# A change to a kernel

A Trainium2 kernel in Tile. Each change is traced through the code before it is run; then its result is given, and at the end why.

## The reference

~~~python
import numpy as np
def setup_inputs():
    return {
        "x": np.random.randn(8192, 8192).astype(np.float32),
    }
def reference(x: np.ndarray) -> np.ndarray:
    return np.std(x, axis=1)
import numpy as _np_drawn
_drawn = setup_inputs
def setup_inputs():
    _np_drawn.random.seed(6380020)
    return _drawn()
~~~

## The kernel

This version passes the check below.

~~~python
from contextlib import ExitStack
import concourse.bass as bass
import concourse.tile as tile
from concourse import bass_utils, mybir
from concourse._compat import with_exitstack
FP32 = mybir.dt.float32
ACTF = mybir.ActivationFunctionType
ALU = mybir.AluOpType
@with_exitstack
def kernel_body(
    ctx: ExitStack,
    tc: tile.TileContext,
    x: bass.AP,
    out: bass.AP,
):
    ctx.enter_context(tc.tile_critical())
    std_kernel(ctx, tc.nc, x, out)
def std_kernel(ctx, nc, x, out):
    P = nc.NUM_PARTITIONS
    R, C = x.shape
    N = float(C)
    F = nc.vector.BN_STATS_FMAX
    SD = nc.vector.BN_STATS_DIM
    AX = mybir.AxisListType.X
    TR = 4
    G = (R // P - TR) // 2
    B0 = 2 * (G - 1)
    T0 = 2 * G * P
    xg = x[0:T0, :].rearrange("(g p j) m -> g p (j m)", g=G, p=P, j=2)
    xt_rows = x[T0:R, :].rearrange("(t p) m -> t p m", p=P)
    out_g = out[0:T0].rearrange("(g q) -> g q", q=2 * P)
    out_t = out[T0:R].rearrange("(t p) -> t p", p=P)
    out_l = out[T0:T0 + P].rearrange("(b i) -> b i", b=4)
    ACT_ROW = 3072
    N_D = float(C - ACT_ROW)
    H = C // 2
    pieces = [(3072, 768), (1536, 1024), (1024, 0), (1024, 512), (512, 0), (512, 0), (512, 0)]
    def sb(name, shape, dt=FP32):
        return ctx.enter_context(nc.sbuf_tensor(name, shape, dt))[:]
    def sem(name):
        return ctx.enter_context(nc.semaphore(name))
    NBUF = 3
    buf = [sb(f"x{i}", [P, 2 * C]) for i in range(NBUF)]
    dump = sb("dump", [P, C], mybir.dt.uint8)
    s_all = sb("s_all", [P, 2 * G + TR])
    q_all = sb("q_all", [P, 2 * G + TR])
    half = sb("half", [P, 2])
    agg = sb("agg", [P, 2 * G + TR - 1 - B0, 2])
    ident = sb("ident", [P, P])
    cinv = sb("cinv", [P, 1])
    nd = sb("nd", [P, 1])
    vN = sb("vN", [P, 2 * G])
    m2 = sb("m2", [P, 2 * G])
    u = sb("u", [P, TR])
    w = sb("w", [P, TR])
    t3 = sb("t3", [P, TR - 1])
    warm = sb("warm", [P, 1])
    fin = sb("fin", [P, 33])
    tr = sb("tr", [P, 32])
    std_l = sb("std_l", [P, 32])
    std_t = sb("std_t", [TR - 1, P])
    std_g = sb("std_g", [G, P, 2])
    n_act = sum(1 for _, a in pieces if a)
    n_bn = sum(-(-(n - a) // F) for n, a in pieces)
    tri = sb("tri", [P, 3 * n_act + n_bn * SD])
    q_p = sb("q_p", [P, n_act])
    m_p = sb("m_p", [P, n_act])
    bns = [sb(f"bn{i}", [P, (C - ACT_ROW) // F * SD]) for i in range(2)]
    ps_t = ctx.enter_context(nc.psum_tensor("ps_t", [TR - 1, P], FP32))[:]
    ps_g = ctx.enter_context(nc.psum_tensor("ps_g", [G, 2, P], FP32))[:]
    class Line:
        def __init__(self, eng, name):
            self.eng, self.sem, self.n = eng, sem(name), 0
        def did(self, ins):
            ins.then_inc(self.sem, 1)
            self.n += 1
            return self.n
        def need(self, line, n):
            self.eng.wait_ge(line.sem, n)
    V = Line(nc.vector, "v")
    A = Line(nc.scalar, "a")
    Q = Line(nc.gpsimd, "q")
    T = Line(nc.tensor, "t")
    free, token, row_done, squared = sem("free"), sem("token"), sem("row_done"), sem("squared")
    lane = [sem(f"lane{i}") for i in range(NBUF)]
    NT = 4 + len(pieces)
    tail = [sem(f"tail{i}") for i in range(NT)]
    done_g, done_t, done_l = sem("done_g"), sem("done_t"), sem("done_l")
    def landed(g):
        return lane[g % NBUF], 16 * (g // NBUF + 1)
    xl, xa, xb = (buf[k % NBUF] for k in (G - 1, G, G + 1))
    for eng in (nc.vector, nc.scalar):
        eng.addr_align(128, offset=0, max_nops=0)
    for g in range(G):
        if g >= NBUF:
            nc.sync.wait_ge(free, g - NBUF + 1)
        nc.sync.dma_start(out=buf[g % NBUF], in_=xg[g]).then_inc(lane[g % NBUF], 16)
    nc.sync.wait_ge(free, G - NBUF + 1)
    for i, t in enumerate((1, 2)):
        nc.sync.dma_start(out=xa[:, i * C:(i + 1) * C], in_=xt_rows[t]).then_inc(tail[i], 16)
    nc.sync.wait_ge(free, G - NBUF + 2)
    for h in range(2):
        nc.sync.dma_start(out=xb[:, h * H:(h + 1) * H],
                          in_=xt_rows[3][:, h * H:(h + 1) * H]).then_inc(tail[2 + h], 16)
    c0 = 0
    for i, (n, _) in enumerate(pieces):
        nc.sync.dma_start(out=xb[:, C + c0:C + c0 + n],
                          in_=xt_rows[0][:, c0:c0 + n]).then_inc(tail[4 + i], 16)
        c0 += n
    def q_op(op, *args, **kw):
        Q.need(Q, Q.n)
        return Q.did(op(*args, **kw))
    q_warm = Q.did(nc.gpsimd.memset(warm, 1.0))
    Q.did(nc.gpsimd.memset(ident, 1.0))
    q_op(nc.gpsimd.affine_select, out=ident, in_=ident, compare_op=ALU.is_equal,
                   fill=0.0, base=0, pattern=[[-1, P]], channel_multiplier=1)
    Q.did(nc.gpsimd.memset(cinv, 1.0 / N))
    Q.did(nc.gpsimd.memset(nd, N_D))
    for j, a in enumerate(a for _, a in pieces if a):
        Q.did(nc.gpsimd.memset(tri[:, 3 * j:3 * j + 1], float(a)))
    Q.did(nc.gpsimd.memset(fin, 0.0))
    v_group = []
    for g in range(G - 1):
        nc.vector.wait_ge(*landed(g))
        v_group.append(V.did(nc.vector.reduce_sum(
            out=s_all[:, 2 * g:2 * g + 2],
            in_=buf[g % NBUF].rearrange("p (j m) -> p j m", j=2), axis=AX)))
    def squash(src, n, func, acc, scale=1.0):
        A.need(A, A.n)
        return nc.scalar.activation(out=dump[:, 0:n], in_=src, func=func, scale=scale, accum_out=acc)
    LOOPS = (G - 1) // NBUF
    A.need(Q, q_warm)
    A.did(nc.scalar.activation(out=warm, in_=warm, func=ACTF.Sqrt))
    with nc.scalar.Fori(0, LOOPS * 2 * NBUF, 2 * NBUF) as col:
        for b in range(NBUF):
            nc.scalar.wait_ge(token, 1)
            nc.scalar.nop().then_inc(token, -1)
            for j in range(2):
                squash(buf[b][:, j * C:(j + 1) * C], C, ACTF.Square,
                       q_all[:, bass.ds(col + (2 * b + j), 1)]).then_inc(row_done, 1)
                nc.scalar.wait_ge(row_done, 1)
                nc.scalar.nop().then_inc(row_done, -1)
            nc.scalar.nop().then_inc(squared, 1)
    a_group = {}
    for g in range(LOOPS * NBUF, G - 1):
        nc.scalar.wait_ge(*landed(g))
        for j in range(2):
            a_group[g] = A.did(squash(buf[g % NBUF][:, j * C:(j + 1) * C], C, ACTF.Square,
                                      q_all[:, 2 * g + j:2 * g + j + 1]))
    a_groups = A.n
    for g in range(G - 1):
        if g < LOOPS * NBUF:
            nc.tensor.wait_ge(*landed(g))
            nc.tensor.nop().then_inc(token, 1)
        T.need(V, v_group[g])
        if g in a_group:
            T.need(A, a_group[g])
        else:
            nc.tensor.wait_ge(squared, g + 1)
        nc.tensor.nop().then_inc(free, 1)
    def bn_cols(bn, k, src):
        n = src.shape[1]
        for d0 in range(0, n, F):
            V.did(nc.vector.bn_stats(out=bn[:, k * SD:(k + 1) * SD], in_=src[:, d0:min(n, d0 + F)]))
            k += 1
        return k
    def aggregated(out_ap, bn):
        V.need(V, V.n)
        return V.did(nc.vector.bn_aggr(out=out_ap, in_=bn))
    def shared(r, parts):
        bn = bns[r % 2]
        k = 0
        for i, (src, arrived) in enumerate(parts):
            a = ACT_ROW // len(parts)
            qa, sa = (q_all[:, r:r + 1], s_all[:, r:r + 1]) if i == 0 else (half[:, 1:2], half[:, 0:1])
            nc.scalar.wait_ge(*arrived)
            A.did(squash(src[:, 0:a], a, ACTF.Square, qa))
            A.did(squash(src[:, 0:a], a, ACTF.Copy, sa))
            nc.vector.wait_ge(*arrived)
            k = bn_cols(bn, k, src[:, a:src.shape[1]])
        aggregated(agg[:, r - B0, :], bn)
    def joined(out_ap, r0, r1):
        n = r1 - r0
        ndb = nd.to_broadcast((P, n))
        cb = cinv.to_broadcast((P, n))
        dm, dv = agg[:, r0 - B0:r1 - B0, 0], agg[:, r0 - B0:r1 - B0, 1]
        u_, w_ = u[:, 0:n], w[:, 0:n]
        q_op(nc.gpsimd.tensor_mul, u_, dm, dm)
        q_op(nc.gpsimd.tensor_add, u_, u_, dv)
        q_op(nc.gpsimd.tensor_mul, u_, u_, ndb)
        q_op(nc.gpsimd.tensor_add, u_, u_, q_all[:, r0:r1])
        q_op(nc.gpsimd.tensor_mul, w_, dm, ndb)
        q_op(nc.gpsimd.tensor_add, w_, w_, s_all[:, r0:r1])
        q_op(nc.gpsimd.tensor_mul, w_, w_, w_)
        q_op(nc.gpsimd.tensor_mul, w_, w_, cb)
        return q_op(nc.gpsimd.tensor_sub, out_ap, u_, w_)
    last = landed(G - 1)
    shared(B0, [(xl[:, 0:C], last)])
    shared(B0 + 1, [(xl[:, C:2 * C], last)])
    v_pair, a_pair = V.n, A.n
    shared(2 * G, [(xa[:, 0:C], (tail[0], 16))])
    Q.need(V, v_group[-1])
    Q.need(A, a_groups)
    q_op(nc.gpsimd.tensor_mul, m2[:, 0:B0], s_all[:, 0:B0], s_all[:, 0:B0])
    q_op(nc.gpsimd.tensor_mul, m2[:, 0:B0], m2[:, 0:B0], cinv.to_broadcast((P, B0)))
    q_op(nc.gpsimd.tensor_sub, vN[:, 0:B0], q_all[:, 0:B0], m2[:, 0:B0])
    Q.need(V, v_pair)
    Q.need(A, a_pair)
    q_groups = joined(vN[:, B0:2 * G], B0, 2 * G)
    vg = vN.rearrange("p (g j) -> p g j", j=2)
    T.need(Q, q_groups)
    for j in range(2):
        T.did(nc.tensor.transpose(ps_g[:, j, :], vg[:, :, j], ident))
    shared(2 * G + 1, [(xa[:, C:2 * C], (tail[1], 16))])
    A.need(T, T.n)
    for j in range(2):
        a_std = A.did(nc.scalar.activation(out=std_g[:, :, j], in_=ps_g[:, j, :], func=ACTF.Sqrt,
                                           scale=1.0 / N))
    nc.sync.wait_ge(A.sem, a_std)
    nc.sync.dma_start(out=out_g, in_=std_g.rearrange("g p j -> g (p j)")).then_inc(done_g, 16)
    r = 2 * G + 2
    shared(r, [(xb[:, 0:H], (tail[2], 16)), (xb[:, H:C], (tail[3], 16))])
    v_blocks, a_blocks = V.n, A.n
    c0, k, j = C, 0, 0
    for i, (n, a) in enumerate(pieces):
        src = xb[:, c0:c0 + n]
        if a:
            cnt, mean, m2v = (tri[:, 3 * j + e:3 * j + e + 1] for e in range(3))
            nc.scalar.wait_ge(tail[4 + i], 16)
            A.did(squash(src[:, 0:a], a, ACTF.Copy, mean, scale=1.0 / a))
            A.did(squash(src[:, 0:a], a, ACTF.Square, q_p[:, j:j + 1]))
            if j == 0:
                Q.need(V, v_blocks)
                Q.need(A, a_blocks)
                q_op(nc.gpsimd.tensor_add, s_all[:, r:r + 1], s_all[:, r:r + 1], half[:, 0:1])
                q_op(nc.gpsimd.tensor_add, q_all[:, r:r + 1], q_all[:, r:r + 1], half[:, 1:2])
                T.need(Q, joined(t3, 2 * G, r + 1))
                T.did(nc.tensor.transpose(ps_t, t3, ident))
            Q.need(A, A.n)
            q_op(nc.gpsimd.tensor_mul, m_p[:, j:j + 1], mean, mean)
            q_op(nc.gpsimd.tensor_mul, m_p[:, j:j + 1], m_p[:, j:j + 1], cnt)
            q_op(nc.gpsimd.tensor_sub, m2v, q_p[:, j:j + 1], m_p[:, j:j + 1])
            j += 1
        nc.vector.wait_ge(tail[4 + i], 16)
        k = bn_cols(tri[:, 3 * n_act:], k, src[:, a:n])
        c0 += n
    A.need(T, T.n)
    a_std = A.did(nc.scalar.activation(out=std_t, in_=ps_t, func=ACTF.Sqrt, scale=1.0 / N))
    nc.sync.wait_ge(A.sem, a_std)
    nc.sync.dma_start(out=out_t[1:TR], in_=std_t).then_inc(done_t, 16)
    V.need(Q, Q.n)
    aggregated(fin[:, 0:2], tri)
    V.need(V, V.n)
    v_fin = V.did(nc.vector.transpose(out=tr, in_=fin[:, 1:33]))
    A.need(V, v_fin)
    A.did(nc.scalar.activation(out=std_l, in_=tr, func=ACTF.Sqrt))
    A.need(A, A.n)
    nc.scalar.dma_start(out=out_l, in_=std_l[0:P:32, :]).then_inc(done_l, 16)
    nc.sync.wait_ge(done_g, 16)
    nc.sync.wait_ge(done_t, 16)
    nc.sync.wait_ge(done_l, 16)
_INS = ['x']
_OUTS = [((8192,), 'float32')]
def kernel(**inputs):
    import numpy as _np
    import concourse.bacc as _bacc
    import concourse.tile as _tile
    from concourse import mybir as _mybir
    from concourse.bass_utils import run_bass_kernel_spmd as _run
    nc = _bacc.Bacc("TRN2", target_bir_lowering=False, num_devices=1)
    arrays, args = {}, []
    for name in _INS:
        a = _np.ascontiguousarray(inputs[name])
        if a.dtype.kind in "iu":
            a = a.astype(_np.int64)
        arrays[f"in_{name}_dram"] = a
        args.append(nc.dram_tensor(f"in_{name}_dram", a.shape, _mybir.dt.from_np(a.dtype), kind="ExternalInput").ap())
    for i, (shape, dtype) in enumerate(_OUTS):
        dt = _mybir.dt.from_np(_np.dtype(dtype))
        args.append(nc.dram_tensor(f"out_{i}_dram", shape, dt, kind="ExternalOutput").ap())
    with _tile.TileContext(nc) as tc:
        kernel_body(tc, *args)
    r = _run(nc, [arrays], core_ids=[0])
    got = tuple(r.results[0][f"out_{i}_dram"] for i in range(len(_OUTS)))
    return got[0]
~~~

## The check

Each version is built for the chip and then run in the instruction-level simulator with its race detector on. The run must end, and the outputs must be finite and agree with the reference within bounds. A version can fail by a data race, a semaphore race, a deadlock, NaN or inf, wrong values, a read of memory that it has not written, or a refusal by the build. The simulator fills memory that was never written with NaN and refuses most reads of bytes that still belong to an earlier tile. Tile gives a tile its slot at its first write; tiles of one tag take their slots in the order in which the code first writes them, while other ready work may be reordered; a deadlock over slots is found when the kernel is built.

## Change 1, to the kernel above

~~~diff
--- before.py
+++ after.py
@@ -13,9 +13,7 @@
     x: bass.AP,
     out: bass.AP,
 ):
-    ctx.enter_context(tc.tile_critical())
-    std_kernel(ctx, tc.nc, x, out)
-def std_kernel(ctx, nc, x, out):
+    nc = tc.nc
     P = nc.NUM_PARTITIONS
     R, C = x.shape
     N = float(C)
@@ -34,12 +32,21 @@
     ACT_ROW = 3072
     N_D = float(C - ACT_ROW)
     H = C // 2
-    pieces = [(3072, 768), (1536, 1024), (1024, 0), (1024, 512), (512, 0), (512, 0), (512, 0)]
+    pieces = [(3072, 768), (1536, 1024), (1024, 0), (1024, 512), (512, 0), (512, 0), (256, 0), (256, 0)]
     def sb(name, shape, dt=FP32):
         return ctx.enter_context(nc.sbuf_tensor(name, shape, dt))[:]
     def sem(name):
-        return ctx.enter_context(nc.semaphore(name))
+        return tc.alloc_semaphore(name)
     NBUF = 3
+    def load(dst, src, s):
+        return nc.sync.dma_start(out=dst, in_=src).then_inc(s, 16)
+    lane = [sem(f"lane{i}") for i in range(NBUF)]
+    with ExitStack() as early:
+        buf0 = [early.enter_context(nc.sbuf_tensor(f"first{i}", [P, 2 * C], FP32))[:] for i in range(NBUF)]
+        first = [load(buf0[0][:16], xg[0][:16], lane[0]), load(buf0[0][16:], xg[0][16:], lane[0])]
+        first += [load(buf0[g], xg[g], lane[g]) for g in range(1, NBUF)]
+        for ins in first:
+            tc.no_tile_sem_insts.add(ins.ins.name)
     buf = [sb(f"x{i}", [P, 2 * C]) for i in range(NBUF)]
     dump = sb("dump", [P, C], mybir.dt.uint8)
     s_all = sb("s_all", [P, 2 * G + TR])
@@ -51,8 +58,7 @@
     nd = sb("nd", [P, 1])
     vN = sb("vN", [P, 2 * G])
     m2 = sb("m2", [P, 2 * G])
-    u = sb("u", [P, TR])
-    w = sb("w", [P, TR])
+    u, w, uq, wq = (sb(n, [P, TR]) for n in ("u", "w", "uq", "wq"))
     t3 = sb("t3", [P, TR - 1])
     warm = sb("warm", [P, 1])
     fin = sb("fin", [P, 33])
@@ -82,37 +88,35 @@
     Q = Line(nc.gpsimd, "q")
     T = Line(nc.tensor, "t")
     free, token, row_done, squared = sem("free"), sem("token"), sem("row_done"), sem("squared")
-    lane = [sem(f"lane{i}") for i in range(NBUF)]
     NT = 4 + len(pieces)
     tail = [sem(f"tail{i}") for i in range(NT)]
     done_g, done_t, done_l = sem("done_g"), sem("done_t"), sem("done_l")
     def landed(g):
-        return lane[g % NBUF], 16 * (g // NBUF + 1)
+        return lane[g % NBUF], 16 * (g // NBUF + 1 + (g % NBUF == 0))
     xl, xa, xb = (buf[k % NBUF] for k in (G - 1, G, G + 1))
+    tc.no_sync_barrier()
+    ctx.enter_context(tc.tile_critical(sync_engine=mybir.EngineType.Pool))
     for eng in (nc.vector, nc.scalar):
         eng.addr_align(128, offset=0, max_nops=0)
-    for g in range(G):
-        if g >= NBUF:
-            nc.sync.wait_ge(free, g - NBUF + 1)
-        nc.sync.dma_start(out=buf[g % NBUF], in_=xg[g]).then_inc(lane[g % NBUF], 16)
+    for g in range(NBUF, G):
+        nc.sync.wait_ge(free, g - NBUF + 1)
+        load(buf[g % NBUF], xg[g], lane[g % NBUF])
     nc.sync.wait_ge(free, G - NBUF + 1)
     for i, t in enumerate((1, 2)):
-        nc.sync.dma_start(out=xa[:, i * C:(i + 1) * C], in_=xt_rows[t]).then_inc(tail[i], 16)
+        load(xa[:, i * C:(i + 1) * C], xt_rows[t], tail[i])
     nc.sync.wait_ge(free, G - NBUF + 2)
     for h in range(2):
-        nc.sync.dma_start(out=xb[:, h * H:(h + 1) * H],
-                          in_=xt_rows[3][:, h * H:(h + 1) * H]).then_inc(tail[2 + h], 16)
+        load(xb[:, h * H:(h + 1) * H], xt_rows[3][:, h * H:(h + 1) * H], tail[2 + h])
     c0 = 0
     for i, (n, _) in enumerate(pieces):
-        nc.sync.dma_start(out=xb[:, C + c0:C + c0 + n],
-                          in_=xt_rows[0][:, c0:c0 + n]).then_inc(tail[4 + i], 16)
+        load(xb[:, C + c0:C + c0 + n], xt_rows[0][:, c0:c0 + n], tail[4 + i])
         c0 += n
     def q_op(op, *args, **kw):
         Q.need(Q, Q.n)
         return Q.did(op(*args, **kw))
     q_warm = Q.did(nc.gpsimd.memset(warm, 1.0))
     Q.did(nc.gpsimd.memset(ident, 1.0))
-    q_op(nc.gpsimd.affine_select, out=ident, in_=ident, compare_op=ALU.is_equal,
+    q_ident = q_op(nc.gpsimd.affine_select, out=ident, in_=ident, compare_op=ALU.is_equal,
                    fill=0.0, base=0, pattern=[[-1, P]], channel_multiplier=1)
     Q.did(nc.gpsimd.memset(cinv, 1.0 / N))
     Q.did(nc.gpsimd.memset(nd, N_D))
@@ -184,7 +188,7 @@
         ndb = nd.to_broadcast((P, n))
         cb = cinv.to_broadcast((P, n))
         dm, dv = agg[:, r0 - B0:r1 - B0, 0], agg[:, r0 - B0:r1 - B0, 1]
-        u_, w_ = u[:, 0:n], w[:, 0:n]
+        u_, w_ = uq[:, 0:n], wq[:, 0:n]
         q_op(nc.gpsimd.tensor_mul, u_, dm, dm)
         q_op(nc.gpsimd.tensor_add, u_, u_, dv)
         q_op(nc.gpsimd.tensor_mul, u_, u_, ndb)
@@ -194,21 +198,33 @@
         q_op(nc.gpsimd.tensor_mul, w_, w_, w_)
         q_op(nc.gpsimd.tensor_mul, w_, w_, cb)
         return q_op(nc.gpsimd.tensor_sub, out_ap, u_, w_)
+    def v_op(op, *args, **kw):
+        V.need(V, V.n)
+        return V.did(op(*args, **kw))
     last = landed(G - 1)
+    V.need(A, a_groups)
+    v_op(nc.vector.scalar_tensor_tensor, out=m2[:, 0:B0], in0=s_all[:, 0:B0], scalar=1.0 / N,
+         in1=s_all[:, 0:B0], op0=ALU.mult, op1=ALU.mult)
+    v_op(nc.vector.tensor_sub, vN[:, 0:B0], q_all[:, 0:B0], m2[:, 0:B0])
     shared(B0, [(xl[:, 0:C], last)])
     shared(B0 + 1, [(xl[:, C:2 * C], last)])
-    v_pair, a_pair = V.n, A.n
+    a_pair = A.n
     shared(2 * G, [(xa[:, 0:C], (tail[0], 16))])
-    Q.need(V, v_group[-1])
-    Q.need(A, a_groups)
-    q_op(nc.gpsimd.tensor_mul, m2[:, 0:B0], s_all[:, 0:B0], s_all[:, 0:B0])
-    q_op(nc.gpsimd.tensor_mul, m2[:, 0:B0], m2[:, 0:B0], cinv.to_broadcast((P, B0)))
-    q_op(nc.gpsimd.tensor_sub, vN[:, 0:B0], q_all[:, 0:B0], m2[:, 0:B0])
-    Q.need(V, v_pair)
-    Q.need(A, a_pair)
-    q_groups = joined(vN[:, B0:2 * G], B0, 2 * G)
+    V.need(A, a_pair)
+    dm, dv = agg[:, 0:2, 0], agg[:, 0:2, 1]
+    u_, w_ = u[:, 0:2], w[:, 0:2]
+    v_op(nc.vector.tensor_mul, u_, dm, dm)
+    v_op(nc.vector.tensor_add, u_, u_, dv)
+    v_op(nc.vector.scalar_tensor_tensor, out=u_, in0=u_, scalar=N_D, in1=q_all[:, B0:2 * G],
+         op0=ALU.mult, op1=ALU.add)
+    V.did(nc.vector.scalar_tensor_tensor(out=w_, in0=dm, scalar=N_D, in1=s_all[:, B0:2 * G],
+                                         op0=ALU.mult, op1=ALU.add))
+    v_op(nc.vector.scalar_tensor_tensor, out=w_, in0=w_, scalar=1.0 / N, in1=w_,
+         op0=ALU.mult, op1=ALU.mult)
+    v_groups = v_op(nc.vector.tensor_sub, vN[:, B0:2 * G], u_, w_)
     vg = vN.rearrange("p (g j) -> p g j", j=2)
-    T.need(Q, q_groups)
+    T.need(V, v_groups)
+    T.need(Q, q_ident)
     for j in range(2):
         T.did(nc.tensor.transpose(ps_g[:, j, :], vg[:, :, j], ident))
     shared(2 * G + 1, [(xa[:, C:2 * C], (tail[1], 16))])
@@ -254,8 +270,8 @@
     v_fin = V.did(nc.vector.transpose(out=tr, in_=fin[:, 1:33]))
     A.need(V, v_fin)
     A.did(nc.scalar.activation(out=std_l, in_=tr, func=ACTF.Sqrt))
-    A.need(A, A.n)
-    nc.scalar.dma_start(out=out_l, in_=std_l[0:P:32, :]).then_inc(done_l, 16)
+    nc.sync.wait_ge(A.sem, A.n)
+    nc.sync.dma_start(out=out_l, in_=std_l[0:P:32, :]).then_inc(done_l, 16)
     nc.sync.wait_ge(done_g, 16)
     nc.sync.wait_ge(done_t, 16)
     nc.sync.wait_ge(done_l, 16)
~~~

### Trace

1. The diff, hunk by hunk. Constants: P=128, C=8192, G=30, B0=58, NBUF=3, LOOPS=9.
- Hunk 1: `tile_critical()` leaves the top of the body; `nc = tc.nc`.
- Hunk 2: the last piece (512,0) becomes two (256,0); `sem` uses `tc.alloc_semaphore`; `lane` is allocated early; tensors `first0..2`, each [128, 16384] fp32, are opened in `early`, loaded by four DMAs, and closed before `x0..2` are opened.
- Hunk 3: new `uq`, `wq`, [128, 4].
- Hunk 4: `landed` adds 16 for lane 0; a barrier and the critical section start here; the load loop starts at g=3; the `affine_select` count is named `q_ident`.
- Hunk 5: `joined` uses `uq`, `wq`.
- Hunk 6: `m2` and `vN` arithmetic moves from GpSimd to VectorE; `ps_g` transposes wait on `v_groups` and `q_ident`.
- Hunk 7: the `out_l` store moves from the ACT queue to SP.

2. Lane counts. Can a wait on `lane[0]` be met early? Two DMAs add 16 each, and `landed(0)` = 16·(0+1+1) = 32. The Trainium skill's "DMA: Bandwidth & Descriptors" warns that two in-flight DMAs on one semaphore can fill a partial count; 32 is the full count of both, and nobody waits for 16. Group 3 is issued after `wait_ge(free, 1)`, which TensorE gives after group 0 is reduced and squared; `landed(3)` = 48. Middle trip: g=15 gives 16·(5+1+1) = 112, from 2+5 = 7 DMAs. g=27 gives 176 from 11 DMAs. Lane 1: g=1 gives 16, g=28 gives 160 from 10 DMAs. Lane 2: g=29 gives 160. Every threshold equals the total issued up to that group.

3. Who writes `x0`, `x1`, `x2` before their first read? The first reads are `reduce_sum(... in_=buf[g % NBUF]...)` for g=0,1,2 and `squash(buf[b][:, j * C:(j + 1) * C], ...)` in the first `Fori` trip. The loads for groups 0 to 2 are `load(buf0[0][:16], ...)`, `load(buf0[0][16:], ...)` and `load(buf0[g], xg[g], lane[g])`, whose destinations are `first0..2`. The first write to any `buf` tensor is `load(buf[0], xg[3], lane[0])`, and it sits behind `wait_ge(free, 1)`. That increment follows `T.need(V, v_group[0])`, so the read of `x0` precedes its first write on every schedule. Likewise `x1` is first written at g=4 and `x2` at g=5.

4. Does address reuse rescue it? `first0..2` take 3·65,536 = 196,608 bytes per partition, and `x0..2` the same; both sets cannot coexist, so `x0..2` must reuse the released space. The allocator's lines are not printed, so the exact offsets are not known. Two cases cover it. If `x0` lies on `first0`, its bytes were last written under the name `first0`, a tensor already closed, and the simulator refuses this read of bytes that still belong to an earlier tile. If it lies elsewhere, part of it is unwritten or belongs to another `first` tensor. In both cases the read after `lane[0] >= 32` is of memory never written as `x0`. The semaphore orders the read after the DMA, so the finding is ownership and not ordering.

5. Space, since the total is near the limit. SD=6 and F=512 are not printed and are taken from the chunk sizes. Buffers 196,608; `dump` 8,192; `s_all`, `q_all` 512; `half` 8; `agg` 40; `ident` 512; `cinv`, `nd` 8; `vN`, `m2` 480; `u`, `w`, `uq`, `wq` 64; `t3` 12; `warm` 4; `fin` 132; `tr`, `std_l` 256; `std_t` 512; `std_g` 1,024; `tri` 348; `q_p`, `m_p` 24; `bns` 480. The sum is 209,216 against about 212,992 usable, per the Trainium skill's "SBUF — State Buffer". The growth is 56 bytes before padding, which fits.

6. Pieces. 3072+1536+1024+1024+512+512+256+256 = 8192. `n_bn` = 5+1+2+1+1+1+1+1 = 13 and `bn_cols` writes k=0..12, so `tri` has 9+78 = 87 columns, all written. `NT` = 12 covers `tail[4]..tail[11]`.

7. Entry to the critical section. The bodies of `tc.alloc_semaphore`, `tc.no_tile_sem_insts`, `tc.no_sync_barrier` and `sync_engine=` are not printed, and the Trainium skill does not say what they do; nothing is concluded from them.

8. The moved `vN[:, 0:58]` work. VectorE wrote `s_all[:, 0:58]` in 29 reductions, and `v_op` waits `V.sem >= 29`. `q_all[:, 0:58]` comes from ScalarE: `a_groups` = 1+4 = 5 covers groups 27 and 28, and each loop row was awaited through `row_done` before ScalarE moved on. Can `V.need(A, 5)` block for ever? ScalarE's groups 27 and 28 need `free >= 25` and `26`, which need only reductions issued earlier on VectorE, so no cycle forms. `tensor_sub` waits for `m2` through `v_op`.

9. The pair, columns 58 and 59. `dm`, `dv` are `agg` rows 0 and 1, written by `bn_aggr`; the first `v_op` waits for all of `V.n`. `V.need(A, a_pair)` = 9 covers the four activations that write `q_all` and `s_all[:, 58:60]`. The one bare `V.did` writes `w_` for the first time and reads only `dm` and `s_all`, both complete by those waits; the next `v_op` waits for it. The values: u = (dm²+dv)·N_D + q, w = dm·N_D + s, then (w/N)·w, then u − w, matching `joined`. All operands are SBUF fp32 starting at partition 0, so the two inputs share a quadrant.

10. Waits removed from GpSimd: `v_group[-1]`, `a_groups`, `v_pair`, `a_pair`. Its remaining work is `joined(t3, 60, 63)` on `agg` rows 2 to 4, behind `Q.need(V, v_blocks)` and `Q.need(A, a_blocks)`, both later counts. `uq`, `wq` are written by `tensor_mul` before being read. TensorE formerly got `ident` through `q_groups`; `T.need(Q, q_ident)` = 3 now supplies it, and `v_groups` covers all 60 columns of `vN`.

11. The last store. `nc.sync.wait_ge(A.sem, A.n)` waits for the `Sqrt` into `std_l`, whose increment is on the activation itself. SP has issued `out_t` by then and waits for `done_l >= 16` afterwards; the order holds.

12. Weighing. Counts, space, the moved arithmetic and the stores all close on quoted lines. One fault remains, and it is certain on every schedule: the first data read of the kernel, of `x0` for group 0 by VectorE or ScalarE, touches bytes written only as `first0`. A builder refusal in the unprinted calls of step 7 would come earlier but is only possible. The forecast is that the simulator stops at that first read as a read of memory belonging to an earlier tensor.

Verdict before the run: it reads memory that it has not written, or goes out of bounds (chance of passing: 14 in 100).

### Result

The version read memory that it had not written, or went out of bounds.

~~~text
RuntimeError: Attempt to read data for sbuf tensor x0 (id: 9) accessed memory that's potentially conflicting with
  - first0 (line 45, id: 6)
~~~

## Trying a fix

Steps 3 and 4 found it: the message's `x0` (id 9) is read for group 0 while its bytes belong to `first0` (id 6, line 45). The early loads must name `x0` to `x2`, so one set of tensors has to be opened before them.

~~~diff
--- before.py
+++ after.py
@@ -42,11 +42,9 @@
         return nc.sync.dma_start(out=dst, in_=src).then_inc(s, 16)
     lane = [sem(f"lane{i}") for i in range(NBUF)]
-    with ExitStack() as early:
-        buf0 = [early.enter_context(nc.sbuf_tensor(f"first{i}", [P, 2 * C], FP32))[:] for i in range(NBUF)]
-        first = [load(buf0[0][:16], xg[0][:16], lane[0]), load(buf0[0][16:], xg[0][16:], lane[0])]
-        first += [load(buf0[g], xg[g], lane[g]) for g in range(1, NBUF)]
-        for ins in first:
-            tc.no_tile_sem_insts.add(ins.ins.name)
     buf = [sb(f"x{i}", [P, 2 * C]) for i in range(NBUF)]
+    first = [load(buf[0][:16], xg[0][:16], lane[0]), load(buf[0][16:], xg[0][16:], lane[0])]
+    first += [load(buf[g], xg[g], lane[g]) for g in range(1, NBUF)]
+    for ins in first:
+        tc.no_tile_sem_insts.add(ins.ins.name)
     dump = sb("dump", [P, C], mybir.dt.uint8)
     s_all = sb("s_all", [P, 2 * G + TR])
~~~

The four early DMAs now write all 128 partitions of `x0` and the whole of `x1` and `x2`, under the names that are read. Lane counts stay 32, 16 and 16, and peak space does not grow. The new risk is a dependency that Tile may see between these DMAs, listed in `no_tile_sem_insts`, and the critical section, since those calls are unprinted. The rest of the change closed on its counts, so a pass is likelier than not. Chance of passing: 77 in 100.

The patched version was refused by the build.

~~~text
AssertionError: I-614: dep I-57 has no proc
  line 295, in kernel: with _tile.TileContext(nc) as tc:
~~~

### A second try, on top of the first

The ownership fault no longer shows, but the first patch fell short: the run ended in the build. The message says I-614 depends on I-57, which has no proc; it prints neither instruction. I-57 is likely one of the four early loads, which `no_tile_sem_insts` names, and I-614 likely belongs to the critical section. The patch made the loads write `x0` to `x2`, the tensors read inside the section, so Tile now sees a dependency that the different names had hidden. Those loads need no wait from Tile: the `lane` waits order every read. A repair has to keep writer and reader on one name and put both inside the section. The four loads therefore become the section's first DMAs, and the exemption and `no_sync_barrier`, which served only loads outside it, go.

~~~diff
--- before.py
+++ after.py
@@ -43,8 +43,4 @@
     lane = [sem(f"lane{i}") for i in range(NBUF)]
     buf = [sb(f"x{i}", [P, 2 * C]) for i in range(NBUF)]
-    first = [load(buf[0][:16], xg[0][:16], lane[0]), load(buf[0][16:], xg[0][16:], lane[0])]
-    first += [load(buf[g], xg[g], lane[g]) for g in range(1, NBUF)]
-    for ins in first:
-        tc.no_tile_sem_insts.add(ins.ins.name)
     dump = sb("dump", [P, C], mybir.dt.uint8)
     s_all = sb("s_all", [P, 2 * G + TR])
@@ -93,6 +89,9 @@
         return lane[g % NBUF], 16 * (g // NBUF + 1 + (g % NBUF == 0))
     xl, xa, xb = (buf[k % NBUF] for k in (G - 1, G, G + 1))
-    tc.no_sync_barrier()
     ctx.enter_context(tc.tile_critical(sync_engine=mybir.EngineType.Pool))
+    load(buf[0][:16], xg[0][:16], lane[0])
+    load(buf[0][16:], xg[0][16:], lane[0])
+    for g in range(1, NBUF):
+        load(buf[g], xg[g], lane[g])
     for eng in (nc.vector, nc.scalar):
         eng.addr_align(128, offset=0, max_nops=0)
~~~

No data instruction of the kernel is left outside the critical section, so Tile has no early DMA to find without a proc. Group 0 still adds 32 to `lane[0]`, groups 1 and 2 add 16 each, and `landed` matches. Space is unchanged. The remaining risk is the end of a section with `sync_engine=` Pool, and the moved VectorE arithmetic; the waits of the latter close on paper. Chance of passing: 87 in 100.

The patched version passed the check.

The run confirms that `x0` to `x2`, loaded and read under one name inside the section, pass in the simulator; it was not run on a chip. The patch cures the fault. It gives up issuing the first loads before the section, and with it `no_tile_sem_insts` and `no_sync_barrier`. That these two "served only loads outside it" is likely, since their bodies are not printed; no run tested dropping `no_sync_barrier` alone. That a repair "has to" put the loads inside the section is too strict: it is the repair that passed, and no run tried the loads outside the section without the exemption.

## Why change 1 failed

The deciding rule for the first fault is the simulator's: most reads of bytes that still belong to an earlier tensor are refused, and this one was. In the original kernel the load loop began at g=0 with `out=buf[g % NBUF]`, so each buffer was written under its own name before it was read.

The second refusal showed only once the early loads and the reads shared a name. Its likely rule is that Tile must be able to order a critical section after an instruction outside it that the section depends on, and that a load named in `no_tile_sem_insts` gives it nothing to order by. The original kernel had its loads inside the section, where the kernel's own semaphores do the ordering.

On a chip the read follows the full semaphore count, so the data would be right if each `x` tensor sat exactly on its `first` tensor; the message shows overlap only, and this was not run.

The trace in hindsight. The forecast was right, and steps 3 and 4 decided it. Step 8 is too narrow where it says that `free >= 25` and `26` need only reductions on VectorE: TensorE also waits for ScalarE's earlier squares through `nc.tensor.wait_ge(squared, g + 1)`; those come earlier on ScalarE, so no cycle forms. Step 10 is too narrow where it gives `joined(t3, 60, 63)` as all of GpSimd's remaining work: GpSimd also adds `half` into `s_all` and `q_all`, behind the same two waits as `joined`, and computes `m_p` and `m2v` behind `Q.need(A, A.n)`.

The first message settles part of step 4: `x0` does overlap `first0`, though the offsets stay unknown. Step 7's calls built without refusal while the names differed; the first try shows that the same calls need not build once the names agree. Step 5 rests on guessed values F=512 and SD=6, and its sum 209,216 and growth of 56 bytes recount on them.

The trace named no second fault in the change itself. The split load with `landed(0)` = 32 and the moved VectorE arithmetic stay in the patched version, which passed.

To carry over. When a change prefetches into a short-lived tensor and later reads the data through a newly opened one, find the first write under the reader's name and check that it precedes the first read. A semaphore wait orders the access but does not make the bytes belong to the new tensor. Once writer and reader share a name, check also that the build can order the two where they stand.
